# A change to a kernel

A Trainium2 kernel in raw Bass. Each change is traced through the code before it is run; then its result is given, and at the end why.

## The inputs

From the reference program:

~~~python
D_MODEL = 1024
BATCH = 1
SEQ = 256
DEPTH = 2
HEAD_DIM = 64
ROPE_DIM = HEAD_DIM // 4
ROPE_THETA = 500000.0
NORM_EPS = 1e-6
NEG = -1e30
BAND_BLOCK = 128
MAX_POS_OFFSET = 4096
NSA_HEADS = D_MODEL // HEAD_DIM
NSA_KV_HEADS = 4
NSA_GROUP = NSA_HEADS // NSA_KV_HEADS
CMP_BLOCK = 32
CMP_STRIDE = 16
CMP_HIDDEN = 4 * HEAD_DIM
SEL_BLOCK = 64
SEL_TOPN = 8
FORCE_SCORE = 1e4
WIN = 512
NSA_Q_CHUNK = 64
NSA_IN = NSA_HEADS * HEAD_DIM + 6 * NSA_KV_HEADS * HEAD_DIM + 3 * NSA_HEADS
DIL_PATTERNS = ((128, 1), (512, 4), (2048, 16))
N_DIL = len(DIL_PATTERNS)
DIL_HEADS = D_MODEL // HEAD_DIM
DIL_IN = N_DIL * 3 * DIL_HEADS * HEAD_DIM
D_FF = ((8 * D_MODEL + 3 * 256 - 1) // (3 * 256)) * 256
N_NSA_LAYERS = (DEPTH + 1) // 2
N_DIL_LAYERS = DEPTH // 2
kernel_name = 'hybrid_nsa_dilated_swiglu_trunk'
_drawn_inputs = setup_inputs
def setup_inputs(seed: int = 0) -> dict:
    key = jax.random.key(seed)
    ks = jax.random.split(key, 20)
    f32 = jnp.float32
    def nrm(k, shape, fan_in):
        return jax.random.normal(k, shape, f32) * (fan_in ** -0.5)
    def gain(k, shape):
        return 1.0 + 0.02 * jax.random.normal(k, shape, f32)
    nA, nB = N_NSA_LAYERS, N_DIL_LAYERS
    x = jax.random.normal(ks[0], (BATCH, SEQ, D_MODEL), f32)
    positions = (jax.random.randint(ks[1], (BATCH, 1), 0, MAX_POS_OFFSET, jnp.int32)
                 + jnp.arange(SEQ, dtype=jnp.int32)[None, :])
    return {
        'x': x,
        'positions': positions,
        'norm_mix_pre': gain(ks[2], (DEPTH, D_MODEL)),
        'norm_mix_post': gain(ks[3], (DEPTH, D_MODEL)),
        'norm_ffn_pre': gain(ks[4], (DEPTH, D_MODEL)),
        'norm_ffn_post': gain(ks[5], (DEPTH, D_MODEL)),
        'ffn_w_gu': nrm(ks[6], (DEPTH, D_MODEL, 2 * D_FF), D_MODEL),
        'ffn_w_down': nrm(ks[7], (DEPTH, D_FF, D_MODEL), D_FF),
        'nsa_w_in': nrm(ks[8], (nA, D_MODEL, NSA_IN), D_MODEL),
        'nsa_cmp_pos': 0.1 * jax.random.normal(ks[9], (nA, CMP_BLOCK, HEAD_DIM), f32),
        'nsa_cmp_wk1': nrm(ks[10], (nA, CMP_BLOCK * HEAD_DIM, CMP_HIDDEN), CMP_BLOCK * HEAD_DIM),
        'nsa_cmp_wk2': nrm(ks[11], (nA, CMP_HIDDEN, HEAD_DIM), CMP_HIDDEN),
        'nsa_cmp_wv1': nrm(ks[12], (nA, CMP_BLOCK * HEAD_DIM, CMP_HIDDEN), CMP_BLOCK * HEAD_DIM),
        'nsa_cmp_wv2': nrm(ks[13], (nA, CMP_HIDDEN, HEAD_DIM), CMP_HIDDEN),
        'nsa_w_o': nrm(ks[14], (nA, NSA_HEADS * HEAD_DIM, D_MODEL), NSA_HEADS * HEAD_DIM),
        'dil_w_in': nrm(ks[15], (nB, D_MODEL, DIL_IN), D_MODEL),
        'dil_w_o': nrm(ks[16], (nB, DIL_HEADS * HEAD_DIM, D_MODEL), DIL_HEADS * HEAD_DIM),
    }
def setup_inputs(seed=0):
    import zlib
    import numpy as np
    out = dict(_drawn_inputs(seed))
    spreads = {}
    factors = {'norm_ffn_post': 3.511}
    for name, (base, spread) in spreads.items():
        noise = np.random.default_rng([zlib.crc32(name.encode()), seed]).standard_normal(out[name].shape)
        drawn = base * np.exp(spread * noise) if base else spread * noise
        out[name] = __import__('jax').numpy.asarray(drawn.astype(out[name].dtype))
    for name, factor in factors.items():
        out[name] = (out[name] * factor).astype(out[name].dtype)
    return out
~~~

## The kernel

This version passes the check below. Parts that the changes do not touch are left out, as marked.

~~~python
from contextlib import ExitStack
import numpy as np
import concourse.bass as bass
from concourse import mybir
ALU = mybir.AluOpType
ACT = mybir.ActivationFunctionType
AX = mybir.AxisListType.X
F32 = mybir.dt.float32
F32R = mybir.dt.float32r
BF16 = mybir.dt.bfloat16
I32 = mybir.dt.int32
P = 128
D = 1024
S = 256
MT = S // P
KT = D // P
DH = 64
# ... lines 18 to 24 left out
SCALE = DH ** -0.5
ROT = DH // 4
# ... lines 27 to 29 left out
PIECE = 2048
RAW = 2
RING = 6
U_NSA = MT * H
AHEAD = 3
# ... lines 35 to 39 left out
FFN_PIECES = 3 * FJ
N_DIL = N_FFN0 + FFN_PIECES
# ... lines 42 to 47 stand in the diff
    def __add__(self, k):
        return Piece(self.n0 + k, self.it)
    @property
    def slot(self):
# ... lines 52 to 54 left out
        return self.n0 % RAW
    def loaded(self):
# ... lines 57 to 62 stand in the diff
                return k < 2 or (k - 2) % 3 < 2
        return False
    def halves(self, k):
        return self.it * (2 * RING) + 2 * self.n0 + k
    def used(self):
        return self.it * RING + self.n0 + 1
def view(t, off, dims, p0=0, n=P):
    width = int(np.prod(t.shape[1:]))
    return bass.AP(t, p0 * width + off, [[width, n]] + [list(d) for d in dims])
def build(nc, x, positions, norm_mix_pre, norm_mix_post, norm_ffn_pre, norm_ffn_post, ffn_w_gu,
# ... lines 73 to 75 left out
    with ctx:
        place = [(int(nc.sbuf_base) + 31) // 32 * 32]
        def sb(name, shape, dt=F32, at=None):
            size = int(np.prod(shape[1:])) * mybir.dt.size(dt)
            if at is None:
                at = place[0]
                place[0] = (at + size + 31) // 32 * 32
            assert at + size <= nc.sbuf_usable_end, name
            return nc.alloc_sbuf_tensor_at(name, shape, dt, offset=at)
# ... lines 85 to 89 left out
        w_hi = sb("w_hi", [P, RING, PIECE], F32R)
        w_lo = sb("w_lo", [P, RING, PIECE], F32R)
# ... lines 92 to 94 left out
        probs = sb("probs", [P, 4, 512], at=at_tmp)
        pair = sb("pair", [P, 2, HK, S], at=at_tmp)
        xt_hi = sb("xt_hi", [P, KT, S], F32R)
        xt_lo = sb("xt_lo", [P, KT, S], F32R)
# ... lines 99 to 107 left out
        at_a = zone(45056)
# ... lines 109 to 114 left out
        qu_t = sb("qu_t", [P, H // 2, S], at=at_a + 8192)
        v_nsa = sb("v_nsa", [P, 2, MT, HK * DH], at=at_a + 32768)
        vc_bd = sb("vc_bd", [64, HK, G * DH], at=at_a + 36864)
# ... lines 118 to 125 stand in the diff
        at_s = zone(10240)
        p_t = sb("p_t", [P, 4, 512], at=at_s)
# ... lines 128 to 134 stand in the diff
        p_cmp = sb("p_cmp", [P, MT, H, 16], at=at_m)
        mask_nsa = sb("mask_nsa", [P, 2 * P], BF16)
# ... lines 137 to 140 left out
        cos2 = sb("cos2", [P, MT, ROT])
        sin2 = sb("sin2", [P, MT, ROT])
# ... lines 143 to 146 left out
        rs = sb("rs", [P, MT])
# ... lines 148 to 150 left out
        rs_perm = sb("rs_perm", [P, MT])
# ... lines 152 to 161 left out
        rope_a = sb("rope_a", [P, 8, ROT], at=at_s + 8192)
        rope_b = sb("rope_b", [P, 8, ROT], at=at_s + 8704)
        ps = ctx.enter_context(nc.psum_tensor("ps", [P, 8, 512], F32))
        def bank(b, off=0, n=512):
            return ps[:, b, off:off + n]
# ... lines 167 to 174 left out
            return 2 * m + j if isinstance(j, int) and j < 2 else j * 2 + m
        def gu_bank(j, m):
# ... lines 177 to 193 stand in the diff
        hi_ready, lo_ready, piece_used = sem("hi_ready"), sem("lo_ready"), sem("piece_used")
        x_loaded = [sem(f"x_loaded{m}") for m in range(MT)]
# ... lines 196 to 204 left out
        acc_done = [sem(f"acc_done{b}") for b in range(5)]
        sq_post = [sem(f"sq_post{b}") for b in range(5)]
        post_ready = [sem(f"post_ready{b}") for b in range(5)]
        h_ready = [sem(f"h_ready{b}") for b in range(5)]
        sq_h = [sem(f"sq_h{b}") for b in range(4)]
        rs_ready = [sem(f"rs_ready{b}") for b in range(4)]
# ... lines 211 to 213 left out
        xt_ready = [sem(f"xt_ready{b}") for b in range(4)]
        proj_done = [sem(f"proj_done{i}") for i in range(2)]
        proj_out = [sem(f"proj_out{i}") for i in range(2)]
        roped = [sem(f"roped{i}") for i in range(2)]
        turned = [sem(f"turned{i}") for i in range(2)]
        turn_out = [sem(f"turn_out{i}") for i in range(2)]
        rope_parts = sem("rope_parts")
# ... lines 221 to 230 left out
        masked = [sem(f"masked{i}") for i in range(2)]
        expd = [sem(f"expd{i}") for i in range(2)]
        normed = [sem(f"normed{i}") for i in range(2)]
        pt_psum = [sem(f"pt_psum{i}") for i in range(2)]
        pt_out = [sem(f"pt_out{i}") for i in range(2)]
        pv_done = [sem(f"pv_done{i}") for i in range(2)]
        ot_hi = [sem(f"ot_hi{i}") for i in range(2)]
        ot_ready = [sem(f"ot_ready{i}") for i in range(2)]
# ... lines 239 to 246 left out
        def _(sp):
            def load(pc, *parts):
                for k, (src, c, dims) in enumerate(parts):
                    if pc.n0 >= RAW and not (pc.woven and k):
                        sp.wait_ge(lo_ready, pc.halves(2 if pc.woven else k + 1) - 2 * RAW)
                    sp.dma_start(view(w_raw, pc.raw * PIECE + c, dims), src)\
                      .then_inc(raw_loaded[pc.raw][k], 16)
            def chunk(n, w, c0, between=None):
                wv = w.rearrange("(k p) c -> p k c", p=P)
                for half in range(2):
                    if half and between:
                        between()
                    load(n + half, *[(wv[:, 4 * half + k:4 * half + k + 2, bass.ds(c0, 512)], 512 * k,
                                      [[512, 2], [1, 512]]) for k in (0, 2)])
# ... lines 261 to 282 left out
            def out_proj(n, w):
                chunk(Piece(n), w[0], 0)
                chunk(Piece(n + 2), w[0], 512)
            def ffn_loads(n0, layer):
# ... lines 287 to 299 left out
                with sp.Fori(0, (FJ - 3) // 2) as it:
                    for s in range(2):
                        step(Piece(n0 + 5 + 3 * s, it), it * 2 + (2 + s))
                step(Piece(n0 + 3 * FJ - 4), FJ - 1)
# ... lines 304 to 314 stand in the diff
                m, half = q // 2, q % 2
                sp.wait_ge(h_ready[4], q + 1)
                sp.dma_start(out[0, m * P:(m + 1) * P, half * 512:(half + 1) * 512],
                             h[:, m, half * 512:(half + 1) * 512]).then_inc(out_stored, 16)
            sp.wait_ge(out_stored, 16 * 2 * MT)
        @block.gpsimd
        def _(pool):
            done = [0]
            def link(ins):
                done[0] += 1
                ins.then_inc(pool_step, 1)
                pool.wait_ge(pool_step, done[0])
# ... lines 327 to 381 left out
        def _(act):
# ... lines 383 to 397 left out
            def xt_out(b, m, half, gain):
                act.wait_ge(xt_psum[b], 2 * m + half + 1)
                for k in range(4):
                    kt = 4 * half + k
                    src, dst = xt_views(b, m, half, kt, xt_hi)
                    ins = act.activation(dst, src, ACT.Copy, scale=g_t[:, 8 * gain + kt:8 * gain + kt + 1])
                ins.then_inc(xt_hi_ready[b], 1)
            def h_squares(b, m):
                act.activation(tmp[:, m, :], h[:, m, :], ACT.Square, accum_out=ssq[:, m:m + 1])\
                   .then_inc(sq_h[b], 1)
# ... lines 408 to 549 left out
            def ot_evac(hk):
                act.wait_ge(pv_done[0], hk + 1)
                act.activation(xt_hi[:, 2 * hk:2 * hk + 2, :],
                               bank(5 + hk % 2).rearrange("p (a t) -> p a t", a=2), ACT.Copy)\
                   .then_inc(ot_hi[0], 1)
            def pt_evac(i, w, n):
                act.wait_ge(pt_psum[i], w + 1)
                act.activation(p_t[:, w % 4, 0:n], bank(3 + w % 2, 0, n), ACT.Copy).then_inc(pt_out[i], 1)
# ... lines 558 to 576 left out
            ot_evac(HK - 1)
            def post_squares(b, m):
# ... lines 579 to 588 stand in the diff
                xt_out(b, 0, 0, gain)
                xt_out(b, 0, 1, gain)
                post_squares(b, 1)
                h_squares(b, 0)
            def ffn(layer, n0):
# ... lines 594 to 645 left out
                if layer == 0:
                    xt_out(2, 0, 0, 1)
                    xt_out(2, 0, 1, 1)
                    h_squares(2, 0)
                post_squares(b + 1, 1)
# ... lines 651 to 737 stand in the diff
            done = [0]
            def link(ins):
                done[0] += 1
                ins.then_inc(dve_step, 1)
                dve.wait_ge(dve_step, done[0])
            def split(n, halves=(0, 1)):
# ... lines 744 to 747 left out
                for k in halves:
                    dve.wait_ge(hi_ready, n.halves(k + 1))
                    c = 1024 * k
                    dve.tensor_tensor(w_lo[:, n.slot, c:c + 1024], w_raw[:, n.raw, c:c + 1024],
                                      w_hi[:, n.slot, c:c + 1024].bitcast(F32), ALU.subtract)\
                       .then_inc(lo_ready, 1)
            def rsqrt(total, dst):
# ... lines 755 to 760 left out
                for i in range(3):
                    link(dve.scalar_tensor_tensor(t, y, hv, y, ALU.mult, ALU.mult))
                    last = dve.scalar_tensor_tensor(y if i < 2 else dst, t, 1.5, y, ALU.add, ALU.mult)
# ... lines 764 to 766 left out
            def h_rs(b, m):
                dve.wait_ge(sq_h[b], m + 1)
                rsqrt(ssq[:, m:m + 1], rs[:, m:m + 1]).then_inc(rs_ready[b], 1)
                dve.wait_ge(rs_ready[b], m + 1)
# ... lines 771 to 913 left out
            def cmp_probs(r):
                p = p_cmp[:, :, 8 * r:8 * r + 8, :]
                link(dve.tensor_tensor(p, p, view(l_c, 8 * r, [[H, MT], [1, 8], [0, 16]]), ALU.mult))
                dve.tensor_tensor(p, p, view(valid_c, 0, [[16, MT], [0, 8], [1, 16]]), ALU.mult)\
                   .then_inc(pc_ready, 1)
            rope(0, 9, stage_rot, 0, 8, 0)
# ... lines 920 to 932 stand in the diff
            def norm_unit(i, w, n, gate_cols):
                dve.wait_ge(expd[i], w + 1)
# ... lines 935 to 942 left out
                ins.then_inc(normed[i], 1)
# ... lines 944 to 947 left out
            def ot_lo(hk):
                dve.wait_ge(ot_hi[0], hk + 1)
                kts = slice(2 * hk, 2 * hk + 2)
                dve.tensor_tensor(xt_lo[:, kts, :], bank(5 + hk % 2).rearrange("p (a t) -> p a t", a=2),
                                  xt_hi[:, kts, :].bitcast(F32), ALU.subtract).then_inc(ot_ready[0], 1)
# ... lines 953 to 970 left out
            def add_post(b, m):
# ... lines 972 to 974 left out
                    dve.wait_ge(gp_loaded[b - 1], 16)
                for half in range(2):
# ... lines 977 to 986 stand in the diff
                xt_lo_out(b, 0, 0, gain)
                xt_lo_out(b, 0, 1, gain)
                add_post(b, 1)
                h_rs(b, 0)
            def ffn(layer, n0):
                def hs_step(j, m):
                    dve.wait_ge(silu_done[layer], ffn_order(j, m) + 1)
                    dve.scalar_tensor_tensor(hs[:, m, :], bank(gu_bank(j, m), 256, 256), rs[:, m:m + 1],
                                             silu[:, m, :], ALU.mult, ALU.mult).then_inc(hs_ready[layer], 1)
                def ht_out(j, m):
                    dve.wait_ge(ht_hi[layer], ffn_order(j, m) + 1)
                    hi = view(st_hi, m * P, [[S, 2], [1, P]])
                    dve.tensor_tensor(view(st_lo, m * P, [[S, 2], [1, P]]),
                                      bank(6 + m, 0, 256).rearrange("p (a t) -> p a t", a=2),
                                      hi.bitcast(F32), ALU.subtract).then_inc(ht_ready[layer], 1)
# ... lines 1002 to 1041 left out
                if layer == 0:
                    xt_lo_out(2, 0, 0, 1)
                    xt_lo_out(2, 0, 1, 1)
                    h_rs(2, 0)
                add_post(2 + 2 * layer, 1)
# ... lines 1047 to 1122 stand in the diff
            owed = [0]
            def mm(o, s, m, start, stop):
                ins = pe.matmul(o, s, m, start=start, stop=stop)
                if owed[0]:
                    owed[0] = 0
                    ins.then_inc(piece_used, 1)
                    return None
                return ins
            def turn(b, k, src, n=P):
                ins = pe.transpose(ps[0:n, b, P * k:P * k + P], src, ident[:, :])
                if owed[0]:
                    owed[0] = 0
                    ins.then_inc(piece_used, 1)
                    return None
                return ins
            def three(o, s_hi, s_lo, m_hi, m_lo, start, stop):
                mm(o, s_hi, m_hi, start, False)
                mm(o, s_hi, m_lo, False, False)
                return mm(o, s_lo, m_hi, False, stop)
            def gemm(b, m, pc, first, last, done=None, mid=None, need=None, by_parity=False):
# ... lines 1143 to 1164 left out
            def xt_turn(b, m, half, src):
                for k in range(4):
                    kt = 4 * half + k
                    ins = turn(xt_bank(b, m, half), k, src[:, m, kt * P:(kt + 1) * P])
                ins.then_inc(xt_psum[b], 1)
# ... lines 1170 to 1299 left out
            def turn_probs(i, w, blocks):
                pe.wait_ge(normed[i], w + 1)
                if w >= 2:
                    pe.wait_ge(pt_out[i], w - 1)
                for k in range(blocks):
                    ins = pe.transpose(bank(3 + w % 2, P * k, P), probs[:, w % 4, P * k:P * k + P],
                                       ident[:, :])
                ins.then_inc(pt_psum[i], 1)
# ... lines 1308 to 1358 left out
            def turn_h2(m, half):
                pe.wait_ge(h_ready[2], 2 * m + half + 1)
                xt_turn(2, m, half, h)
# ... lines 1362 to 1390 left out
                def need(m):
                    return lambda half: pe.wait_ge(xt_ready[b], 2 * m + half + 1)
# ... lines 1393 to 1425 left out
            def turn_rs():
                pe.wait_ge(rs_ready[2], 2)
                for m in range(MT):
                    for par in range(2):
# ... lines 1430 to 1517 stand in the diff
       "nsa_cmp_wv2", "nsa_w_o", "dil_w_in", "dil_w_o"]
def kernel(**inputs):
# ... lines 1520 to 1523 left out
    for name in _IN:
        a = np.ascontiguousarray(inputs[name])
        arrays[f"in_{name}"] = a
        args.append(nc.dram_tensor(f"in_{name}", a.shape, mybir.dt.from_np(a.dtype),
                                   kind="ExternalInput").ap())
# ... lines 1529 to 1532 left out
~~~

## The check

Each version is built for the chip and then run in the instruction-level simulator with its race detector on. The run must end, and the outputs must be finite and agree with the reference within bounds. A version can fail by a data race, a semaphore race, a deadlock, NaN or inf, wrong values, a read of memory that it has not written, or a refusal by the build. The simulator fills memory that was never written with NaN and refuses most reads of bytes that still belong to an earlier tile.

## Change 1, to the kernel above

~~~diff
--- before.py
+++ after.py
@@ -42,6 +42,37 @@
 N_DILO = N_DIL + 36
 N_FFN1 = N_DILO + 4
 N_END = N_FFN1 + FFN_PIECES
+DIL_G = 4
+QK, V01, V2 = "qk", "v01", "v2"
+def dil_chunks(g):
+    qk = [(QK, p) for p in range(3)]
+    if g == 0:
+        return qk + [(V01, 0), (V2, 0)]
+    return [(V01, 0)] + [(V2, 0)] * (g == 2) + qk
+class Tile:
+    def __init__(self, e, g, chunk, kind, pat, m, qk_no):
+        self.e, self.g, self.chunk, self.kind, self.pat, self.m, self.qk_no = e, g, chunk, kind, pat, m, qk_no
+def dil_tiles():
+    tiles, chunk, qk_no = [], 0, 0
+    for g in range(DIL_G):
+        kinds = dil_chunks(g)
+        order = [(i, m) for i in range(len(kinds)) for m in range(MT)]
+        if g == 0:
+            order[1], order[2] = order[2], order[1]
+        for i, m in order:
+            kind, pat = kinds[i]
+            tiles.append(Tile(len(tiles), g, chunk + i, kind, pat, m, qk_no if kind == QK else None))
+            qk_no += kind == QK
+        chunk += len(kinds)
+    return tiles
+TILES = dil_tiles()
+LAST_E = len(TILES)
+N_TURNS = sum(x.kind == QK for x in TILES)
+def pair_start(g, t):
+    slots = [2 * x.e for x in TILES if x.g == g + 1]
+    return slots[0] + 2 + (3 if len(slots) == 8 else 4) * t
+def pairs_at(s, phase):
+    return [(g, t) for g in range(DIL_G - 1) for t in range(4) if pair_start(g, t) + phase == s]
 class Piece:
     def __init__(self, n0, it=0):
         self.n0, self.it = n0, it
@@ -57,6 +88,8 @@
         return self.it * (16 * RING // RAW) + 16 * (self.n0 // RAW + 1)
     @property
     def woven(self):
+        if N_DIL <= self.n0 < N_DILO:
+            return True
         for first in (N_FFN0, N_FFN1):
             k = self.n0 - first
             if 0 <= k < FFN_PIECES - 1:
@@ -118,8 +151,11 @@
         tb_f = sb("tb_f", [P, 16, HK, 16], at=at_a + 36864)
         pc_t = sb("pc_t", [64, 2 * HK, P], at=at_a + 40960)
         stage_nsa = sb("stage_nsa", [P, MT, 512], at=at_a + 40960)
-        qk_t = sb("qk_t", [P, 3, 2, 4, S], at=at_a)
-        v_dil = sb("v_dil", [P, 3, MT, 512], at=at_a + 24576)
+        qk_t = sb("qk_t", [P, 4, 4, S], at=at_a)
+        v01 = sb("v01", [P, 2, 2, MT, 4 * DH], at=at_a + 16384)
+        v2 = sb("v2", [P, 3, MT, 4 * DH], at=at_a + 24576)
+        ot_hi_s = sb("ot_hi_s", [P, 6, S], F32R, at=at_a + 30720)
+        ot_lo_s = sb("ot_lo_s", [P, 6, S], F32R, at=at_a + 36864)
         silu = sb("silu", [P, MT, 256], at=at_a)
         hs = sb("hs", [P, MT, 256], at=at_a + 2048)
         k_z = sb("k_z", [P, 2, 2, HK, S], at=at_a + 16384)
@@ -128,7 +164,8 @@
         st_hi = sb("st_hi", [P, 512], F32R, at=at_s)
         st_lo = sb("st_lo", [P, 512], F32R, at=at_s + 2048)
         stage_rot = sb("stage_rot", [P, MT, 512], at=at_s)
-        stage_dil = sb("stage_dil", [P, MT, 512], at=at_s)
+        stage_dil = sb("stage_dil", [P, 2, 512], at=at_s)
+        p_t2 = sb("p_t2", [P, 2, 512], at=at_s + 4096)
         at_m = zone(2048)
         mask_dil = sb("mask_dil", [P, MT, 512], BF16, at=at_m)
         hid_v = sb("hid_v", [P, 2 * HK, G, 16], at=at_m)
@@ -177,17 +214,20 @@
             return 4 + (j if isinstance(j, int) and j < 2 else m)
         def score_bank(w):
             return (0, 2, 1)[w % 3]
-        def tile_order(c, m, first):
-            return c + 2 * m if first and c < 2 else 2 * c + m
-        def proj_bank(c, m, first):
-            return (6, 5)[m] if first and c == 1 else m
-        def pair_units(hg, t):
-            return 16 * hg + 2 * t, 16 * hg + 2 * t + 1
-        def ot_bank(hg, jq):
-            return 5 + jq if hg == 0 else 7 - 2 * jq
-        def ot_views(hg, jq, dst):
-            return (view(ps, ot_bank(hg, jq) * 512, [[S, 2], [P, 2], [1, P]]),
-                    view(dst, (4 * hg + 2 * jq) * S, [[S, 2], [1, 2], [2, P]]))
+        def pair_units(g, t):
+            return 8 * g + 2 * t, 8 * g + 2 * t + 1
+        def qk_slot(g, pat):
+            return (3 * g + pat) % 4
+        OT_BANK, PT_BANK = 7, 6
+        def dil_score_bank(w):
+            return 4 + w % 2
+        def ot_home(kt):
+            return (ot_hi_s, ot_lo_s, kt) if kt < 6 else (xt_hi, xt_lo, kt)
+        def ot_dst(g, lo):
+            t = ot_home(2 * g)
+            return view(t[lo], t[2] * S, [[S, 2], [1, 2], [2, P]])
+        def ot_src():
+            return view(ps, OT_BANK * 512, [[S, 2], [P, 2], [1, P]])
         def sem(name):
             return ctx.enter_context(nc.semaphore(name))
         raw_loaded = [[sem(f"raw_loaded{i}_{k}") for k in range(2)] for i in range(RAW)]
@@ -304,11 +344,19 @@
                 dn_load(Piece(n0 + FFN_PIECES - 1), FJ - 1)
             out_proj(N_NSAO, nsa_w_o)
             ffn_loads(N_FFN0, 0)
-            for hg in range(2):
-                with sp.Fori(0, 3) as pat:
-                    for t in range(3):
-                        chunk(Piece(N_DIL + 18 * hg + 2 * t, pat), dil_w_in[0],
-                              pat * (3 * D) + (t * D + hg * 512))
+            wv_dil = dil_w_in[0].rearrange("(k p) c -> p k c", p=P)
+            def dil_chunk(n, cols):
+                for half in range(2):
+                    load(Piece(n + half), *[(wv_dil[:, 4 * half:4 * half + 4, c:c + 256], 256 * k,
+                                             [[512, 4], [1, 256]]) for k, c in enumerate(cols)])
+            n = N_DIL
+            for g in range(DIL_G):
+                for kind, pat in dil_chunks(g):
+                    c = g * 4 * DH
+                    dil_chunk(n, {QK: (3 * D * pat + c, 3 * D * pat + D + c),
+                                  V01: (2 * D + c, 5 * D + c),
+                                  V2: (8 * D + c, 8 * D + c + 4 * DH)}[kind])
+                    n += 2
             out_proj(N_DILO, dil_w_o)
             ffn_loads(N_FFN1, 1)
             for q in range(2 * MT):
@@ -579,10 +627,11 @@
                 act.wait_ge(acc_done[b], m + 1)
                 act.activation(tmp[:, m, :], ps[:, 2 * m:2 * m + 2, :].rearrange("p a c -> p (a c)"),
                                ACT.Square, accum_out=ssq[:, MT + m:MT + m + 1]).then_inc(sq_post[b], 1)
-            def to_ffn(b, n, gain):
-                split(n + 3)
-                split(n + 4)
-                split(n + 5)
+            def to_ffn(b, n, gain, began=False):
+                if not began:
+                    split(n + 3)
+                    split(n + 4)
+                    split(n + 5)
                 post_squares(b, 0)
                 split(n + 6)
                 split(n + 7)
@@ -651,87 +700,108 @@
                 split(n0 + FFN_PIECES + 2)
             to_ffn(1, N_NSAO, 2)
             ffn(0, N_FFN0)
-            act.sem_inc(proj_out[1], 2)
-            act.sem_inc(turn_out[1], 2)
-            def dil_proj(hg, pat, n, first=False):
-                e0 = 18 * hg
-                t0 = 12 * hg
-                def evac(c, m):
-                    act.wait_ge(proj_done[1], pat * 6 + (e0 + tile_order(c, m, first) + 1))
-                    dst = stage_dil[:, m, :] if c < 2 else view(v_dil, pat * (MT * 512) + m * 512, [[1, 512]])
-                    if first and c == 0:
-                        act.wait_ge(rs_ready[2], m + 1)
-                    if first and (c, m) == (2, 0):
+            def dil_evac(x):
+                act.wait_ge(proj_done[1], x.e + 1)
+                b = bank(x.e % 2)
+                if x.kind == QK:
+                    if x.e in (0, 2):
+                        act.wait_ge(rs_ready[2], x.m + 1)
+                    ins = act.activation(stage_dil[:, x.qk_no % 2, :], b, ACT.Copy, scale=rs[:, x.m:x.m + 1])
+                else:
+                    if x.g == 0 and x.kind == V01 and x.m == 0:
                         act.wait_ge(rs_perm_ready, 1)
-                    scale = (rs if c < 2 else rs_perm)[:, m:m + 1]
-                    act.activation(dst, bank(proj_bank(c, m, first)), ACT.Copy, scale=scale)\
-                       .then_inc(proj_out[1], 1)
-                def turn(c, m):
-                    act.wait_ge(turned[1], pat * 4 + (t0 + tile_order(c, m, first) + 1))
-                    act.activation(view(qk_t, pat * (2 * 4 * S) + (c * 4 * S + m * 64), [[S, 4], [P, 2], [1, 64]]),
-                                   view(ps, (2 + m) * 512, [[P, 4], [1, 2], [2, 64]]), ACT.Copy,
-                                   scale=1.0 if c else -SCALE)\
-                       .then_inc(turn_out[1], 1)
-                if first:
-                    split(n)
-                    evac(0, 0)
-                    xt_out(2, 1, 0, 1)
-                    xt_out(2, 1, 1, 1)
-                    turn(0, 0)
-                    evac(1, 0)
-                    h_squares(2, 1)
-                    split(n + 1)
-                    split(n + 2)
-                    turn(1, 0)
-                    evac(0, 1)
-                    split(n + 3)
-                    turn(0, 1)
-                    evac(1, 1)
-                    split(n + 4)
-                    evac(2, 0)
-                    split(n + 5)
-                    evac(2, 1)
-                    turn(1, 1)
+                    dst = view(v01, ((x.g % 2) * 2 * MT + x.m) * 256, [[MT * 256, 2], [1, 256]]) \
+                        if x.kind == V01 else \
+                        view(v2, (x.g % 3 * MT + x.m) * 256, [[MT * 256, 2], [1, 256]]) if x.g == 0 else None
+                    b2 = b.rearrange("p (a c) -> p a c", a=2)
+                    if dst is not None:
+                        ins = act.activation(dst, b2, ACT.Copy, scale=rs_perm[:, x.m:x.m + 1])
+                    else:
+                        for k, slot in enumerate((2, 0)):
+                            ins = act.activation(v2[:, slot, x.m, :], b2[:, k, :], ACT.Copy,
+                                                 scale=rs_perm[:, x.m:x.m + 1])
+                ins.then_inc(proj_out[1], 1)
+            def dil_turn_out(x):
+                if x.kind != QK:
                     return
-                split(n)
-                evac(0, 0)
-                split(n + 1)
-                evac(0, 1)
-                split(n + 2, (0,))
-                turn(0, 0)
-                split(n + 2, (1,))
-                evac(1, 0)
-                turn(0, 1)
-                split(n + 3)
-                evac(1, 1)
-                split(n + 4, (0,))
-                turn(1, 0)
-                split(n + 4, (1,))
-                evac(2, 0)
-                split(n + 5)
-                evac(2, 1)
-                turn(1, 1)
-            def ot_dil(hg, jq):
-                act.wait_ge(pv_done[1], 2 * hg + jq + 1)
-                src, dst = ot_views(hg, jq, xt_hi)
-                act.activation(dst, src, ACT.Copy).then_inc(ot_hi[1], 1)
-            for hg in range(2):
-                if hg == 0:
-                    dil_proj(0, 0, Piece(N_DIL + AHEAD), first=True)
-                with act.Fori(0, 3 - (hg == 0)) as it:
-                    k = int(hg == 0)
-                    dil_proj(hg, it + k, Piece(N_DIL + 18 * hg + 6 * k + AHEAD, it))
-                for t in range(8 + 2):
-                    if t >= 2:
-                        for w in pair_units(hg, t - 2):
-                            pt_evac(1, w, 512)
-                    if t < 8:
-                        for w in pair_units(hg, t):
-                            exp_unit(1, w, 512, 1)
-                    if hg == 1 and t in (0, 2, 7):
-                        ot_dil(*{0: (0, 0), 2: (0, 1), 7: (1, 0)}[t])
-            ot_dil(1, 1)
-            to_ffn(3, N_DILO, 3)
+                act.wait_ge(turned[1], x.qk_no + 1)
+                for t, scale in enumerate((-SCALE, 1.0)):
+                    ins = act.activation(view(qk_t, (qk_slot(x.g, x.pat) * 4 + 2 * t) * S + x.m * 64,
+                                              [[S, 2], [P, 2], [1, 64]]),
+                                         view(ps, (2 + x.qk_no % 2) * 512 + 2 * P * t, [[P, 2], [1, 2], [2, 64]]),
+                                         ACT.Copy, scale=scale)
+                ins.then_inc(turn_out[1], 1)
+            def dil_pt_out(w):
+                act.wait_ge(pt_psum[1], w + 1)
+                act.activation(p_t2[:, w % 2, :], bank(PT_BANK), ACT.Copy).then_inc(pt_out[1], 1)
+            def dil_ot_hi(g):
+                act.wait_ge(pv_done[1], g + 1)
+                act.activation(ot_dst(g, 0), ot_src(), ACT.Copy).then_inc(ot_hi[1], 1)
+            def dil_attend(s):
+                for g, t in pairs_at(s, 0):
+                    exp_unit(1, pair_units(g, t)[0], 512, 1)
+                for g, t in pairs_at(s, 1):
+                    exp_unit(1, pair_units(g, t)[1], 512, 1)
+                for g, t in pairs_at(s, 2):
+                    dil_pt_out(pair_units(g, t)[0])
+                for g, t in pairs_at(s, 3):
+                    dil_pt_out(pair_units(g, t)[1])
+                for g, t in pairs_at(s, 4):
+                    if t == 3:
+                        dil_ot_hi(g)
+            n = N_DIL + AHEAD
+            split(n)
+            dil_evac(TILES[0])
+            xt_out(2, 1, 0, 1)
+            xt_out(2, 1, 1, 1)
+            dil_turn_out(TILES[0])
+            dil_evac(TILES[1])
+            h_squares(2, 1)
+            split(n + 1)
+            split(n + 2)
+            dil_turn_out(TILES[1])
+            dil_evac(TILES[2])
+            split(n + 3)
+            dil_turn_out(TILES[2])
+            for e in range(4, LAST_E):
+                k = 2 * TILES[e].chunk + TILES[e].m
+                dil_evac(TILES[e - 1])
+                split(n + k, (0,))
+                dil_attend(2 * e)
+                dil_turn_out(TILES[e - 1])
+                split(n + k, (1,))
+                dil_attend(2 * e + 1)
+            def exp_of(t, odd):
+                exp_unit(1, pair_units(3, t)[odd], 512, 1)
+            def pt_of(t, odd):
+                dil_pt_out(pair_units(3, t)[odd])
+            n = N_DILO
+            dil_evac(TILES[-1])
+            split(n + 3, (0,))
+            dil_turn_out(TILES[-1])
+            split(n + 3, (1,))
+            exp_of(0, 0)
+            exp_of(0, 1)
+            split(n + 4, (0,))
+            exp_of(1, 0)
+            pt_of(0, 0)
+            exp_of(1, 1)
+            pt_of(0, 1)
+            split(n + 4, (1,))
+            exp_of(2, 0)
+            pt_of(1, 0)
+            exp_of(2, 1)
+            pt_of(1, 1)
+            split(n + 5, (0,))
+            exp_of(3, 0)
+            pt_of(2, 0)
+            exp_of(3, 1)
+            pt_of(2, 1)
+            split(n + 5, (1,))
+            pt_of(3, 0)
+            pt_of(3, 1)
+            dil_ot_hi(3)
+            to_ffn(3, N_DILO, 3, began=True)
             ffn(1, N_FFN1)
         @block.vector
         def _(dve):
@@ -920,13 +990,13 @@
             split(15)
             cmp_scores(0)
             cmp_less_max(0)
-            def mask_unit(i, w, n, masks):
+            def mask_unit(i, w, n, masks, b=None):
                 dve.wait_ge(scores[i], w + 1)
                 if w >= 4:
                     dve.wait_ge(pt_psum[i], w - 3)
                 for br, mask in enumerate(masks):
                     ins = dve.tensor_tensor_reduce(
-                        out=probs[:, w % 4, br * n:(br + 1) * n], in0=bank(score_bank(w), br * n, n),
+                        out=probs[:, w % 4, br * n:(br + 1) * n], in0=bank(score_bank(w) if b is None else b, br * n, n),
                         in1=mask, scale=1.0, scalar=INF, op0=ALU.add, op1=ALU.min,
                         accum_out=mn[:, w % 4, br:br + 1])
                 ins.then_inc(masked[i], 1)
@@ -977,10 +1047,11 @@
                     c = slice(512 * half, 512 * half + 512)
                     dve.scalar_tensor_tensor(tmp[:, m, c], bank(2 * m + half), rs_post[:, m:m + 1],
                                              g_post[:, c], ALU.mult, ALU.mult).then_inc(post_ready[b], 1)
-            def to_ffn(b, n, gain):
-                split(n + 3)
-                split(n + 4)
-                split(n + 5)
+            def to_ffn(b, n, gain, began=False):
+                if not began:
+                    split(n + 3)
+                    split(n + 4)
+                    split(n + 5)
                 add_post(b, 0)
                 split(n + 6)
                 split(n + 7)
@@ -1047,76 +1118,89 @@
                 split(n0 + FFN_PIECES + 2)
             to_ffn(1, N_NSAO, 2)
             ffn(0, N_FFN0)
-            def dil_proj(hg, pat, n, first=False):
-                e0 = 18 * hg
-                def rot(c, m):
-                    e = tile_order(c, m, first)
-                    rope_dil(pat * 6 + (e0 + e + 3), pat * 4 + (12 * hg + e + 1), m)
-                if first:
-                    split(n)
-                    rot(0, 0)
-                    xt_lo_out(2, 1, 0, 1)
-                    xt_lo_out(2, 1, 1, 1)
-                    rot(1, 0)
-                    h_rs(2, 1)
-                    split(n + 1)
-                    split(n + 2, (0,))
-                    rot(0, 1)
-                    split(n + 2, (1,))
-                    split(n + 3)
-                    rot(1, 1)
+            def dil_rope(x):
+                if x.kind != QK:
+                    return
+                at, table = x.qk_no % 2 * 512, x.m * ROT
+                x16 = view(stage_dil, at, [[DH, 8], [1, ROT]])
+                dve.wait_ge(proj_out[1], x.e + 1)
+                dve.tensor_tensor(rope_a[:, :, :], x16, view(cos2, table, [[0, 8], [1, ROT]]), ALU.mult)
+                dve.tensor_tensor(rope_b[:, :, 0:8], view(stage_dil, at + 8, [[DH, 8], [1, 8]]),
+                                  view(sin2, table, [[0, 8], [1, 8]]), ALU.mult)
+                dve.tensor_tensor(rope_b[:, :, 8:16], view(stage_dil, at, [[DH, 8], [1, 8]]),
+                                  view(sin2, table + 8, [[0, 8], [1, 8]]), ALU.mult)\
+                   .then_inc(rope_parts, 1)
+                dve.wait_ge(rope_parts, x.qk_no + 1)
+                dve.tensor_tensor(x16, rope_a[:, :, :], rope_b[:, :, :], ALU.add).then_inc(roped[1], 1)
+                dve.wait_ge(roped[1], x.qk_no + 1)
+            def dil_mask(g, t):
+                for w in pair_units(g, t):
+                    mask_unit(1, w, 512, [mask_dil[:, t % 2, :]], dil_score_bank(w))
+            def dil_norm(g, t, odd):
+                norm_unit(1, pair_units(g, t)[odd], 512, [None])
+            def dil_ot_lo(g):
+                dve.wait_ge(ot_hi[1], g + 1)
+                dve.tensor_tensor(ot_dst(g, 1), ot_src(), ot_dst(g, 0).bitcast(F32), ALU.subtract)\
+                   .then_inc(ot_ready[1], 1)
+            def dil_attend(s, late):
+                if not late:
+                    for g, t in pairs_at(s, 1):
+                        dil_norm(g, t, 0)
+                    for g, t in pairs_at(s, 0):
+                        dil_mask(g, t)
+                else:
+                    for g, t in pairs_at(s, 1):
+                        dil_norm(g, t, 1)
+                    for g, t in pairs_at(s, 5):
+                        if t == 3:
+                            dil_ot_lo(g)
+            n = N_DIL + AHEAD
+            split(n)
+            dil_rope(TILES[0])
+            xt_lo_out(2, 1, 0, 1)
+            xt_lo_out(2, 1, 1, 1)
+            dil_rope(TILES[1])
+            h_rs(2, 1)
+            split(n + 1)
+            split(n + 2, (0,))
+            dil_rope(TILES[2])
+            split(n + 2, (1,))
+            split(n + 3)
+            for e in range(4, LAST_E):
+                k = 2 * TILES[e].chunk + TILES[e].m
+                dil_rope(TILES[e - 1])
+                if e == 4:
                     dve.wait_ge(rs_turned, 1)
                     dve.tensor_copy(rs_perm[:, :], bank(7, 0, MT)).then_inc(rs_perm_ready, 1)
-                    split(n + 4)
-                    split(n + 5)
-                    return
-                split(n)
-                rot(0, 0)
-                split(n + 1)
-                rot(0, 1)
-                split(n + 2)
-                rot(1, 0)
-                split(n + 3)
-                rot(1, 1)
-                split(n + 4)
-                split(n + 5)
-            def rope_dil(staged, products, m):
-                x16 = view(stage_dil, m * 512, [[DH, 8], [1, ROT]])
-                table = m
-                dve.wait_ge(proj_out[1], staged)
-                dve.tensor_tensor(rope_a[:, :, :], x16, view(cos2, table * ROT, [[0, 8], [1, ROT]]), ALU.mult)
-                dve.tensor_tensor(rope_b[:, :, 0:8], view(stage_dil, m * 512 + 8, [[DH, 8], [1, 8]]),
-                                  view(sin2, table * ROT, [[0, 8], [1, 8]]), ALU.mult)
-                dve.tensor_tensor(rope_b[:, :, 8:16], view(stage_dil, m * 512, [[DH, 8], [1, 8]]),
-                                  view(sin2, table * ROT + 8, [[0, 8], [1, 8]]), ALU.mult)\
-                   .then_inc(rope_parts, 1)
-                dve.wait_ge(rope_parts, products)
-                dve.tensor_tensor(x16, rope_a[:, :, :], rope_b[:, :, :], ALU.add).then_inc(roped[1], 1)
-                dve.wait_ge(roped[1], products)
-            def ot_dil(hg, jq):
-                dve.wait_ge(ot_hi[1], 2 * hg + jq + 1)
-                src, dst = ot_views(hg, jq, xt_lo)
-                _, hi = ot_views(hg, jq, xt_hi)
-                dve.tensor_tensor(dst, src, hi.bitcast(F32), ALU.subtract).then_inc(ot_ready[1], 1)
-            for hg in range(2):
-                if hg == 0:
-                    dil_proj(0, 0, Piece(N_DIL + AHEAD), first=True)
-                with dve.Fori(0, 3 - (hg == 0)) as it:
-                    k = int(hg == 0)
-                    dil_proj(hg, it + k, Piece(N_DIL + 18 * hg + 6 * k + AHEAD, it))
-                if hg == 0:
                     dve.wait_ge(dilmask_ready, 1)
-                for t in range(8 + 1):
-                    if t < 8:
-                        for w in pair_units(hg, t):
-                            mask_unit(1, w, 512, [mask_dil[:, t % 2, :]])
-                    if t >= 1:
-                        for w in pair_units(hg, t - 1):
-                            norm_unit(1, w, 512, [None])
-                    if hg == 1 and t in (1, 3, 8):
-                        ot_dil(*{1: (0, 0), 3: (0, 1), 8: (1, 0)}[t])
-            ot_dil(1, 1)
-            to_ffn(3, N_DILO, 3)
+                dil_attend(2 * e, False)
+                split(n + k, (0,))
+                dil_attend(2 * e, True)
+                dil_attend(2 * e + 1, False)
+                split(n + k, (1,))
+                dil_attend(2 * e + 1, True)
+            n = N_DILO
+            dil_rope(TILES[-1])
+            split(n + 3, (0,))
+            dil_mask(3, 0)
+            split(n + 3, (1,))
+            dil_norm(3, 0, 0)
+            dil_mask(3, 1)
+            dil_norm(3, 0, 1)
+            split(n + 4, (0,))
+            dil_norm(3, 1, 0)
+            dil_mask(3, 2)
+            dil_norm(3, 1, 1)
+            split(n + 4, (1,))
+            dil_norm(3, 2, 0)
+            dil_mask(3, 3)
+            dil_norm(3, 2, 1)
+            split(n + 5, (0,))
+            dil_norm(3, 3, 0)
+            dil_norm(3, 3, 1)
+            split(n + 5, (1,))
+            dil_ot_lo(3)
+            to_ffn(3, N_DILO, 3, began=True)
             ffn(1, N_FFN1)
         @block.tensor
         def _(pe):
@@ -1430,88 +1514,141 @@
                         ins = pe.matmul(ps[64 * m:64 * m + 64, 7, par:par + 1],
                                         view(ident, par, [[2, 64]]), rs[:, m:m + 1], start=True, stop=True)
                 ins.then_inc(rs_turned, 1)
-            def dil_proj(hg, pat, n, first=False):
-                def proj(c, m, **hooks):
-                    pe.wait_ge(proj_out[1], pat * 6 + (18 * hg + tile_order(c, m, first) + 1))
-                    gemm(proj_bank(c, m, first), m, n + 2 * c, m == 0, m == 1, done=proj_done[1],
-                         by_parity=c == 2, **hooks)
-                def turns_of(c, m):
-                    t = tile_order(c, m, first)
-                    pe.wait_ge(roped[1], pat * 4 + (12 * hg + t + 1))
-                    pe.wait_ge(turn_out[1], pat * 4 + (12 * hg + t + 1 + (first and c)))
-                    for k in range(4):
-                        ins = turn(2 + m, k, stage_dil[:, m, P * k:P * k + P])
-                    ins.then_inc(turned[1], 1)
-                if first:
-                    def need(m):
-                        return lambda half: pe.wait_ge(xt_ready[2], 2 * m + half + 1)
-                    proj(0, 0, need=need(0))
-                    turn_h2(1, 0)
-                    turn_h2(1, 1)
-                    proj(1, 0, mid=lambda: turns_of(0, 0))
-                    proj(0, 1, need=need(1), mid=lambda: turns_of(1, 0))
-                    proj(1, 1, mid=lambda: turns_of(0, 1))
-                    turn_rs()
-                    proj(2, 0)
-                    proj(2, 1)
-                    turns_of(1, 1)
+            def dil_gemm(x, mid, need=None):
+                if x.e >= 2:
+                    pe.wait_ge(proj_out[1], x.e - 1)
+                gemm(x.e % 2, x.m, Piece(N_DIL + 2 * x.chunk), x.m == 0, x.m == 1, done=proj_done[1],
+                     by_parity=x.kind != QK, need=need, mid=mid)
+            def dil_turn(x):
+                if x.kind != QK:
                     return
-                proj(0, 0)
-                proj(0, 1)
-                turns_of(0, 0)
-                proj(1, 0)
-                turns_of(0, 1)
-                proj(1, 1)
-                turns_of(1, 0)
-                proj(2, 0)
-                proj(2, 1)
-                turns_of(1, 1)
-            def qk(pat, t, j, c, n):
-                return view(qk_t, ((pat * 2 + t) * 4 + j // 2) * S + c, [[1, n]], p0=DH * (j % 2), n=DH)
-            def scores_pair_dil(hg, t):
-                m, ws = t % 2, pair_units(hg, t)
-                for w in ws:
-                    if w >= 3:
-                        pe.wait_ge(masked[1], w - 2)
+                pe.wait_ge(roped[1], x.qk_no + 1)
+                if x.qk_no >= 2:
+                    pe.wait_ge(turn_out[1], x.qk_no - 1)
+                for k in range(4):
+                    ins = turn(2 + x.qk_no % 2, k, stage_dil[:, x.qk_no % 2, P * k:P * k + P])
+                ins.then_inc(turned[1], 1)
+            def head(g, pat, t, j, c, n):
+                return view(qk_t, (qk_slot(g, pat) * 4 + 2 * t + j // 2) * S + c, [[1, n]],
+                            p0=DH * (j % 2), n=DH)
+            def dil_scores(g, t):
+                m, ws = t % 2, pair_units(g, t)
+                if ws[0] >= 2:
+                    pe.wait_ge(masked[1], ws[0])
                 for pat, c, k0, n in ((0, 0, 0, S), (1, 256, m * P, P), (2, 384, m * P, P)):
                     for odd, w in enumerate(ws):
                         j = t // 2 * 2 + odd
-                        ins = pe.matmul(bank(score_bank(w), c, n), qk(pat, 0, j, m * P, P),
-                                        qk(pat, 1, j, k0, n), start=True, stop=True)
+                        ins = mm(bank(dil_score_bank(w), c, n), head(g, pat, 0, j, m * P, P),
+                                 head(g, pat, 1, j, k0, n), True, True)
                         if pat == 2:
                             ins.then_inc(scores[1], 1)
-            def pv_pair_dil(hg, t):
-                m, ws = t % 2, pair_units(hg, t)
-                if (hg, t) == (1, 4):
-                    pe.wait_ge(ot_ready[1], 1)
+            def dil_turn_probs(w):
+                pe.wait_ge(normed[1], w + 1)
+                if w >= 1:
+                    pe.wait_ge(pt_out[1], w)
+                for k in range(4):
+                    ins = turn(PT_BANK, k, probs[:, w % 4, P * k:P * k + P])
+                ins.then_inc(pt_psum[1], 1)
+            def dil_pv(g, t):
+                m, ws = t % 2, pair_units(g, t)
+                if t == 0 and g:
+                    pe.wait_ge(ot_ready[1], g)
                 pe.wait_ge(pt_out[1], ws[1] + 1)
-                c = ot_bank(hg, t // 4) * 512 + t // 2 % 2 * S + m * P
+                c = OT_BANK * 512 + t // 2 * S + m * P
                 for k, (pat, mk) in enumerate(((0, 0), (0, 1), (1, m), (2, m))):
                     for odd, w in enumerate(ws):
                         j = t // 2 * 2 + odd
-                        ins = pe.matmul(view(ps, c, [[1, P]], p0=DH * odd, n=DH),
-                                        v_dil[:, pat, mk, j * DH:(j + 1) * DH],
-                                        p_t[:, w % 4, P * k:P * k + P], start=k == 0, stop=k == 3)
-                if t % 4 == 3:
+                        v = v01[:, g % 2, pat, mk, j * DH:(j + 1) * DH] if pat < 2 else \
+                            v2[:, g % 3, mk, j * DH:(j + 1) * DH]
+                        ins = mm(view(ps, c, [[1, P]], p0=DH * odd, n=DH), v,
+                                 p_t2[:, w % 2, P * k:P * k + P], k == 0, k == 3)
+                if t == 3:
                     ins.then_inc(pv_done[1], 1)
-            for hg in range(2):
-                if hg == 0:
-                    dil_proj(0, 0, Piece(N_DIL), first=True)
-                assert owed[0] == 0
-                with pe.Fori(0, 3 - (hg == 0)) as it:
-                    k = int(hg == 0)
-                    dil_proj(hg, it + k, Piece(N_DIL + 18 * hg + 6 * k, it))
-                pe.wait_ge(proj_out[1], 2 + 18 * (hg + 1))
-                pe.wait_ge(turn_out[1], 2 + 12 * (hg + 1))
-                for t in range(8 + 3):
-                    if 2 <= t < 10:
-                        for w in pair_units(hg, t - 2):
-                            turn_probs(1, w, 4)
-                    if t < 8:
-                        scores_pair_dil(hg, t)
-                    if t >= 3:
-                        pv_pair_dil(hg, t - 3)
-            out_proj(3, N_DILO, ot_ready[1])
+            def dil_attend(s):
+                for g, t in pairs_at(s, 2):
+                    dil_turn_probs(pair_units(g, t)[0])
+                for g, t in pairs_at(s, 4):
+                    dil_pv(g, t)
+                for g, t in pairs_at(s, 0):
+                    if t == 0:
+                        pe.wait_ge(turn_out[1], 6 * (g + 1))
+                    dil_scores(g, t)
+                for g, t in pairs_at(s, 3):
+                    dil_turn_probs(pair_units(g, t)[1])
+            def need(m):
+                return lambda half: pe.wait_ge(xt_ready[2], 2 * m + half + 1)
+            def between(e):
+                def mid():
+                    dil_turn(TILES[e - 1])
+                    dil_attend(2 * e + 1)
+                return mid
+            dil_gemm(TILES[0], None, need=need(0))
+            turn_h2(1, 0)
+            turn_h2(1, 1)
+            dil_gemm(TILES[1], between(1))
+            dil_gemm(TILES[2], between(2), need=need(1))
+            dil_gemm(TILES[3], between(3))
+            turn_rs()
+            for e in range(4, LAST_E):
+                dil_attend(2 * e)
+                dil_gemm(TILES[e], between(e))
+            n = N_DILO
+            def o_part(m, c, kts):
+                for kt in kts:
+                    p, u = Piece(n + 2 * c + kt // 4), kt % 4
+                    if m == 0 and u % 2 == 0:
+                        pe.wait_ge(lo_ready, p.halves(u // 2 + 1))
+                    hi, lo, at = ot_home(kt)
+                    if kt % 2 == 0:
+                        pe.wait_ge(ot_ready[1], kt // 2 + 1)
+                    cols = slice(m * P, (m + 1) * P)
+                    ins = three(bank(2 * m + c), hi[:, at, cols], lo[:, at, cols],
+                                w_hi[:, p.slot, 512 * u:512 * u + 512], w_lo[:, p.slot, 512 * u:512 * u + 512],
+                                kt == 0, kt == KT - 1)
+                    if kt == KT - 1 and c == 1:
+                        ins.then_inc(acc_done[3], 1)
+                        owed[0] = m
+                    elif m == 1 and u == 3:
+                        ins.then_inc(piece_used, 1)
+            def probs_of(t, odd):
+                dil_turn_probs(pair_units(3, t)[odd])
+            o_part(0, 0, (0, 1, 2))
+            dil_turn(TILES[-1])
+            o_part(0, 0, (3, 4, 5))
+            pe.wait_ge(turn_out[1], N_TURNS)
+            dil_scores(3, 0)
+            o_part(0, 1, (0, 1, 2))
+            dil_scores(3, 1)
+            o_part(0, 1, (3,))
+            probs_of(0, 0)
+            o_part(0, 1, (4, 5))
+            probs_of(0, 1)
+            dil_scores(3, 2)
+            o_part(1, 0, (0, 1))
+            dil_pv(3, 0)
+            probs_of(1, 0)
+            o_part(1, 0, (2, 3))
+            probs_of(1, 1)
+            dil_scores(3, 3)
+            o_part(1, 0, (4, 5))
+            dil_pv(3, 1)
+            probs_of(2, 0)
+            o_part(1, 1, (0, 1))
+            probs_of(2, 1)
+            o_part(1, 1, (2,))
+            dil_pv(3, 2)
+            probs_of(3, 0)
+            o_part(1, 1, (3,))
+            probs_of(3, 1)
+            o_part(1, 1, (4, 5))
+            dil_pv(3, 3)
+            o_part(0, 0, (6, 7))
+            o_part(0, 1, (6, 7))
+            o_part(1, 0, (6, 7))
+            for half in range(2):
+                pe.wait_ge(h_ready[3], half + 1)
+                xt_turn(3, 0, half, h)
+            o_part(1, 1, (6, 7))
             ffn(1, N_FFN1)
 _IN = ["x", "positions", "norm_mix_pre", "norm_mix_post", "norm_ffn_pre", "norm_ffn_post", "ffn_w_gu",
        "ffn_w_down", "nsa_w_in", "nsa_cmp_pos", "nsa_cmp_wk1", "nsa_cmp_wk2", "nsa_cmp_wv1",
~~~

### Trace

1. Diff by hunk.
- Tables: `dil_tiles`, `TILES`, `pair_start`, `pairs_at` fix the slot of every tile and of the attention units of groups 0 to 2.
- `woven` becomes true for pieces in `N_DIL <= n0 < N_DILO`, which alters the sp wait in `load`.
- Buffers: `qk_t` [P,4,4,S], `v01`, `v2`, `ot_hi_s`, `ot_lo_s` in zone a; `stage_dil` [P,2,512] and `p_t2` in zone s.
- Helpers: `qk_slot`, `OT_BANK` 7, `PT_BANK` 6, score banks 4 and 5, `ot_home`, `ot_dst`.
- sp: chunked loads of 18 chunks, 36 pieces.
- act, dve, pe: the two looped head groups become four unrolled groups, with attention of group g placed among the tiles of group g+1. Semaphores `proj_done[1]`, `proj_out[1]`, `roped[1]`, `turned[1]`, `turn_out[1]`, `scores[1]`, `masked[1]`, `expd[1]`, `normed[1]`, `pt_psum[1]`, `pt_out[1]`, `pv_done[1]`, `ot_hi[1]`, `ot_ready[1]`.
- `to_ffn(..., began)`, `mask_unit(..., b)`, and a new out projection `o_part`.

2. Tiles by hand. Group 0 has 5 chunks, so e0..e9: e0 QK0 m0, e1 QK1 m0 (the swap), e2 QK0 m1, e3 QK1 m1, e4 and e5 QK2, e6 and e7 V01, e8 and e9 V2. Group 1 has 4 chunks: e10, e11 V01, e12..e17 QK. Group 2: e18, e19 V01, e20, e21 V2, e22..e27 QK. Group 3: e28, e29 V01, e30..e35 QK. `LAST_E` is 36, `N_TURNS` 24, and 18 chunks make 36 pieces, which agrees with `N_DILO = N_FFN1 - 4 = N_DIL + 36`.

3. Zone a bytes. `qk_t` 4*4*256*4 = 16384; `v01` 8192 to 24576; `v2` 6144 to 30720; `ot_hi_s` 6144 to 36864; `ot_lo_s` to 43008, under 45056. Zone s: `stage_dil` 4096, `p_t2` 4096 to 8192, where `rope_a` starts. All fit without overlap.

4. Slot arithmetic: `return slots[0] + 2 + (3 if len(slots) == 8 else 4) * t`. For g=0, slots[0]=20, length 8: starts 22, 25, 28, 31. For g=1, slots[0]=36, length 10: 38, 42, 46, 50. For g=2, slots[0]=56: 58, 61, 64, 67. The engine loops run `for e in range(4, LAST_E)` with s = 2e and 2e+1, so s covers 8..71.

5. Does every phase fall within s <= 71? Phase 4 of g=2, t=3 is 71: `dil_pv(2,3)` and `dil_ot_hi(2)` run. Phase 5 is used by dve only, `for g, t in pairs_at(s, 5): if t == 3: dil_ot_lo(g)`. For g=0 it is 36, for g=1 it is 55, for g=2 it is 72. Slot 72 is never visited. The dve tail calls only `dil_ot_lo(3)`, so `dil_ot_lo(2)` is never issued.

6. Consequence of step 5. `ot_ready[1]` reaches 2 after groups 0 and 1. On pe, `o_part(0, 0, (3, 4, 5))` at kt=4 does `pe.wait_ge(ot_ready[1], 3)`. The only further increment is `dil_ot_lo(3)`, which waits `ot_hi[1]` 4, which needs `pv_done[1]` 4, from `dil_pv(3,3)`, later on pe. That is a cycle: pe stops for ever. This is certain, but sits after slot 71; earlier places must be checked.

7. `qk_t` has four slots, `(3 * g + pat) % 4`. Group 0 uses 0, 1, 2; group 1 uses 3, 0, 1; group 2 uses 2, 3, 0; group 3 uses 1, 2, 3. Thus group 1's pat 1 (e14, e15) overwrites slot 0, which group 0's pat 0 scores read. Is that overwrite ordered after the last read?

8. The overwriting side. The pe mid hook is `dil_turn(TILES[e - 1])` followed by `dil_attend(2 * e + 1)`. For e=15 it transposes tile 14, incrementing `turned[1]`, and only then calls `dil_attend(31)`. In that call `pairs_at(31, 0)` gives (0,3), so `dil_scores(0, 3)` is issued after the transposes of tile 14. On act, iteration e=15 runs `dil_turn_out(TILES[14])`, whose only wait is `act.wait_ge(turned[1], x.qk_no + 1)`. It then writes `qk_slot(1, 1)*4 + 2*t`, that is slot 0, sub-slots 0..3, columns 0..63 and 128..191 (m=0).

9. The reading side. `dil_scores(0, 3)` has m=1 and j=2, 3, so j//2 is 1. For pat 0 it reads slot 0, sub-slot 1, columns 128..255 as the stationary operand, and sub-slot 3, columns 0..255 as the moving operand. These bytes overlap act's write.

10. Is there any other order? Before tile 14's turn out, act waits for `proj_done[1]` of e14, `hi` work in `split`, and `dil_attend(30)`. At s=30 phase 2 of (0,2) (start 28) is `dil_pt_out`, waiting `pt_psum[1]`. None of these waits on `scores[1]`, `masked[1]` or `expd[1]` of units 6 and 7. The first act wait that implies the scores of (0,3) is `exp_unit` at s=31, after the write. From the pe side, `dil_scores` waits `masked[1]` 6, which concerns units 4 and 5, and `turn_out[1]` only for t=0. So pe's read and act's write are unordered: the engines run in parallel, and the Trainium skill's architecture overview states that they synchronise only through semaphores. This is a data race on SBUF.

11. Does it recur elsewhere? Group 2's pat 1 (e24) writes slot 3; its turn is in the mid of gemm 25, s=51, while `dil_scores(1,3)` is at s=50, issued before. Since the TensorE page of the Trainium skill has MATMULs completing in program order, that one is ordered by `turned[1]`. Group 3's pat 1 (e32) writes slot 2, turned in the mid of e33 before `dil_attend(67)`, and `dil_scores(2,3)` is at 67 and reads slot 2 as group 2's pat 0. The race repeats there.

12. V buffers. Group 2's V01 (e18) overwrites `v01` slot 0; `dil_pv(0,3)` is at s=35, before gemm 18 at e=18, and act waits on that gemm's `proj_done[1]`. Ordered. `v2` slot 0 is rewritten at e20, later still. Group 3's V01 (e28) follows `dil_pv(1,3)` at s=54. These hold.

13. `stage_dil` slot q%2: act reaches the evacuation of QK q only after `dil_turn_out` of q-1, which waited `turned[1]` q, so turn q-2 has ended. `p_t2` slot w%2: pe's `dil_turn_probs(w)` at phases 2 and 3 of the next pair follows the earlier `dil_pv` at phase 4 for starts three apart only by slots: `dil_turn_probs` of t+1 is at start+5, after start+4. That holds through `pt_psum[1]`. The bodies of `split`, `gemm` and `exp_unit` are left out, so nothing is concluded on them.

14. Weighing. Two faults come from the same placement: the unordered `qk_t` slot 0 write against `dil_scores(0, 3)` at e=15, and the missing `dil_ot_lo(2)` that stalls pe after slot 71. The race is present on every schedule, because no semaphore orders the pair, and it is met far earlier in the run. The forecast is a data race reported by the detector, with the deadlock waiting behind it.

Verdict before the run: it fails with a data race (chance of passing: 2 in 100).

### Result

The version failed with a data race.

~~~text
RaceCondition: Single-core race (core 0)
WRITE(qk_t_78) without proper synchronization with prior op READ(qk_t_78) which is PE instruction #2150, but this WRITE is only synchronized with PE instructions through #2149.
Prior Instruction I-6208 :  PE Matmult wait:S[masked1]>=6 out=[dt.float32@ps_set+2048:[[4096, 128], [1, 256]]] in=[dt.float32@qk_t_78_set+768:[[4096, 64], [1, 256]], dt.float32@qk_t_78_set+384:[[4096, 64], [1, 128]]] start_tensor_calc=True stop_tensor_calc=True tile_size=(64, 128) tile_position=(0, 0) 
Current Instruction I-1716 : ACT Activation wait:S[turned1]>=9 out=[dt.float32@qk_t_78_set:[[4096, 128], [128, 4], [1, 64]]] in=[dt.float32@ps_set+1024:[[4096, 128], [128, 2], [1, 2], [2, 64]], 0, -0.125, 0] func=ActivationFunctionType.Copy 
~~~

## Trying a fix

Step 10 found this race: PE #2150, waiting masked1>=6, is a pat 0 matmul of dil_scores(0, 3), and ACT's turned1>=9 write is tile 14's turn out, ordered only through transpose #2149. Scores must precede the transposes; swapping the hook's calls also mends group 2's repeat.

~~~diff
--- before.py
+++ after.py
@@ -1181,4 +1181,5 @@
                 dil_attend(2 * e + 1, True)
             n = N_DILO
+            dil_ot_lo(2)
             dil_rope(TILES[-1])
             split(n + 3, (0,))
@@ -1580,6 +1581,6 @@
             def between(e):
                 def mid():
+                    dil_attend(2 * e + 1)
                     dil_turn(TILES[e - 1])
-                    dil_attend(2 * e + 1)
                 return mid
             dil_gemm(TILES[0], None, need=need(0))
@@ -1609,5 +1610,5 @@
                         ins.then_inc(acc_done[3], 1)
                         owed[0] = m
-                    elif m == 1 and u == 3:
+                    elif m == 1 and (c, kt) in ((0, 3), (0, 7), (1, 6)):
                         ins.then_inc(piece_used, 1)
             def probs_of(t, odd):
~~~

turned[1] now also covers the scores, whose waits need only earlier slots. dil_ot_lo(2) supplies the third ot_ready[1] and removes the stall of step 6. In o_part, piece n + 2 was counted before n + 1, which likely lets split(n + 7) overwrite weights still in use; its increment moves to kt 6, with the total kept. Left-out split and gemm lines are the remaining risk, yet a pass is more likely than not. Chance of passing: 77 in 100.

The patched version passed the check.

The run confirms that the patched version passes; it was not run on a chip. The swap cures the race by putting the last reads before the transposes. It gives up only the earlier place of those transposes in each hook. No run tested the added `dil_ot_lo(2)` or the moved `piece_used` increment alone, so the run does not show that either was needed. The increment rests partly on left-out waits, as the try's "likely" says.

## Why change 1 failed

The deciding rule comes from the Trainium skill's architecture overview: engines are ordered only by semaphores. A semaphore raised on a transpose covers PE's earlier instructions, not a matmul issued after it. By that rule a chip could also read overwritten keys or queries; not run there.

The old kernel kept `qk_t` whole per head group, and ACT evacuated every unit's probabilities before the next group's tiles.

The trace in hindsight. Steps 8 to 10 decided the race: they name the slot, the tile, the read and the missing wait. Step 11's repeat at e33 (s = 67) has the same order, and the same swap removes it; not run separately.

The stall of steps 5 and 6 recounts: 67 + 5 = 72 against a last slot of 71. The race came first, so the stall was never seen in a run; the patched version adds the missing call.

One place went unexamined in the trace: `o_part` signals `piece_used` for c=1, kt=3 before c=0, kt=7 is read, so the count can likely release a piece early; the waits on it are left out. The patched version moves that increment to kt=6, after the read.

To carry over. When a buffer is cut to fewer slots than two overlapping groups need, find the last reader of each reused slot and check that the next writer waits on a semaphore raised by that reader or by an instruction ordered after it. Evaluate slot formulas at the last pair too, against the loop's last slot.
